# A change to a kernel

A Trainium2 kernel in raw Bass. Each change is traced through the code before it is run; then its result is given, and at the end why.

## The inputs

From the reference program:

~~~python
D_MODEL = 1024
BATCH = 1
SEQ = 512
DEPTH = 1
GRID_W = 64
CTX_LEN = 256
HEAD_DIM = 64
ATTN_HEADS = 8
ATTN_KV_HEADS = 2
GQA_GROUP = ATTN_HEADS // ATTN_KV_HEADS
RET_HEADS = 8
ATTN_WIDTH = ATTN_HEADS * HEAD_DIM
KV_WIDTH = ATTN_KV_HEADS * HEAD_DIM
RET_WIDTH = RET_HEADS * HEAD_DIM
MIX_WIDTH = ATTN_WIDTH + RET_WIDTH
IN_PROJ_WIDTH = ATTN_WIDTH + 2 * KV_WIDTH + 4 * RET_WIDTH
SPLITS = (ATTN_WIDTH, ATTN_WIDTH + KV_WIDTH, ATTN_WIDTH + 2 * KV_WIDTH,
          ATTN_WIDTH + 2 * KV_WIDTH + RET_WIDTH, ATTN_WIDTH + 2 * KV_WIDTH + 2 * RET_WIDTH,
          ATTN_WIDTH + 2 * KV_WIDTH + 3 * RET_WIDTH)
FFN_HIDDEN = -(-8 * D_MODEL // (3 * 256)) * 256
N_MOD = 6
QBLOCK = 128
RET_CHUNK = 128
ROPE_BASE = 10000.0
ATTN_SCALE = HEAD_DIM ** -0.5
EPS = 1e-6
N_MIXERS = 2
N_HY_LAYERS = (DEPTH + N_MIXERS - 1) // N_MIXERS
N_ML_LAYERS = DEPTH // N_MIXERS
SHORT_W = 3
HY_EMB_BANDS = 16
HY_EMB_DIM = 1 + 2 * HY_EMB_BANDS
HY_FILTER_WIDTH = 64
ML_HEADS = 4
def setup_inputs(seed=0):
    out = dict(first_inputs(seed))
    for name, value in second_inputs(seed + 1).items():
        if name != "x":
            out[name + "_2"] = value
    return out
def setup_inputs(seed=0):
    import zlib
    import numpy as np
    out = dict(_drawn_inputs(seed))
    spreads = {}
    factors = {'g_post_mix': 3.685,
     'g_pre_ffn': 2.929,
     'g_post_ffn': 3.753,
     'q_norm_g': 8.0,
     'k_norm_g': 8.0,
     'mod_b_2': 3.708,
     'norm_g_2': 8.0,
     'final_g_2': 19.845,
     'hy_b_in_2': 8.0,
     'hy_sc_b_2': 8.0,
     'hy_f_b1_2': 8.0,
     'hy_f_b2_2': 8.0,
     'hy_f_b3_2': 7.363,
     'hy_freq_2': 8.0,
     'hy_b_out_2': 200.0,
     'ffn_conv_b_2': 58.98}
    for name, (base, spread) in spreads.items():
        noise = np.random.default_rng([zlib.crc32(name.encode()), seed]).standard_normal(out[name].shape)
        drawn = base * np.exp(spread * noise) if base else spread * noise
        out[name] = jnp.asarray(drawn.astype(out[name].dtype))
    for name, factor in factors.items():
        out[name] = (out[name] * factor).astype(out[name].dtype)
    return out
~~~

## The kernel

This version passes the check below. Parts that the changes do not touch are left out, as marked.

~~~python
from contextlib import ExitStack
import numpy as np
import concourse.bass as bass
from concourse import mybir
F32 = mybir.dt.float32
F32R = mybir.dt.float32r
ALU = mybir.AluOpType
ACT = mybir.ActivationFunctionType
P = 128
D = 1024
KT = D // P
L = 512
LC = 256
LA = L + LC
HD = 64
HALF = HD // 2
NPAIR = 4
VW = 3 * HD + 8 * HD
# ... lines 19 to 89 left out
def build(nc, xT, ctxT, cols, mats, w, rope, rdist, crow, mod_x, mod_w, mod_c, posT, fw, fwout, decay, fwd4, inv, out):
    def sb(name, at, shape, dt=F32):
        return nc.alloc_sbuf_tensor_at(name, shape, dt, offset=BASE + at)
    with ExitStack() as stack:
        BASE = (nc.sbuf_base + 63) // 64 * 64
        K = 1024
# ... lines 96 to 112 left out
        o_t = o_ws + 4 * U2 * 4
        o_h = o_t + 20 * K
        H = sb("H", o_h, [P, 2, KT, L], F32R)
        Y = sb("Y", o_h, [P, KT, L])
        o_r = o_h + 32 * K
        assert BASE + o_r + 102 * K <= nc.sbuf_usable_end, (BASE + o_r + 102 * K, nc.sbuf_usable_end)
        sqb = sb("sqb", o_t, [P, 2, L])
        rstd = sb("rstd", o_t + 4 * K, [P, L])
        rstdc = sb("rstdc", o_t + 16 * K, [P, LC])
        accc = sb("accc", o_t + 17 * K, [P, LC])
        tb = sb("tb", o_t + 6 * K, [P, 4, L])
        acc = sb("acc", o_t + 14 * K, [P, L])
        rtmp = sb("rtmp", o_t + 18 * K, [P, L])
# ... lines 126 to 132 left out
        V = sb("V", o_r + 16 * K, [P, LA // P, VW])
        rd = sb("rd", o_r + 16 * K + LA // P * VW * 4, [P, 4, P])
        Dg = sb("Dg", o_r + 16 * K + LA // P * VW * 4, [P, 4, P])
        assert LA // P * VW * 4 + 2 * K <= 19 * K
        ropet = sb("ropet", o_r + 96 * K, [P, 2, L])
        KA = sb("KA", o_r + 35 * K, [P, LA])
        KR = sb("KR", o_r + 38 * K, [P, NPAIR, LA])
        QA = sb("QA", o_r + 50 * K, [P, NPAIR, L])
        QR = sb("QR", o_r + 58 * K, [P, NPAIR, L])
        G = sb("G", o_r + 66 * K, [P, NPAIR, L])
        VT = sb("VT", o_t, [P, 2, LA])
        RU = sb("RU", o_t + 6 * K, [P, 2, LA])
# ... lines 145 to 151 stand in the diff
        Kst = sb("Kst", o_r + 75 * K, [P, 2, LA], F32R)
        K2 = sb("K2", o_r + 81 * K, [P, 2, LA], F32R)
        dtmp = sb("dtmp", o_r + 87 * K, [P, P])
        crow_t = sb("crow_t", o_r + 88 * K, [P, 2, D])
        assert 2 * D * 4 <= 8 * K
        qd = sb("qd", o_r + 92 * K, [P, 2, NPAIR, P])
        sink = sb("sink", o_r + 100 * K, [P, D], mybir.dt.bfloat16)
# ... lines 159 to 167 stand in the diff
                 [sb(f"mfirst{i}", o_r + 24 * K + 4 * K * (i - 8), [P, U1]) for i in range(8, 12)]
        mring = [sb("mring0", o_t + 8 * K, [P, D]), sb("mring1", o_t + 16 * K, [P, D]), sb("mring2", o_r + 96 * K, [P, D])]
        mwin = [sb("mwin0", o_r + 50 * K, [P, D]), sb("mwin1", o_r + 54 * K, [P, D])]
        sink_w = sb("sink_w", o_r + 81 * K, [P, D], mybir.dt.bfloat16)
        Ym = sb("Ym", o_r, [P, KT, L])
        hid = sb("hid", o_r, [P, 2, FT, L], F32R)
        sl = sb("sl", o_t, [P, 2, L])
        hv = sb("hv", o_t + 4 * K, [P, 2, L])
        cva = sb("cva", o_t + 14 * K, [P, 2, ROWS, GRID_W])
# ... lines 177 to 189 left out
        cb_ = sb("cb_", o_t, [P, 2, L + 2])
        ca = sb("ca", o_t + 5 * K, [P, 2, L])
# ... lines 192 to 194 left out
        zp = [zA[:, 0, :], zA[:, 1, :], sb("zp2", o_t + 11 * K, [P, 512]), sb("zp3", o_t + 13 * K, [P, 512])]
        zE = sb("zE", o_t + 15 * K, [P, 2, 512])
        zF = sb("zF", o_r + 84 * K, [P, 2, 512])
        yt = sb("yt", o_t, [P, 2, L])
        yv = sb("yv", o_t + 4 * K, [P, 2, L])
        hyt = sb("hyt", o_t + 16 * K, [P, 2, L])
        centre = sb("centre", o_r + 74 * K, [P, P])
        upw = sb("upw", o_r + 80 * K, [P, 2, 2, U1], F32R)
        PS = stack.enter_context(nc.psum_tensor("PS", [P, 8, 512], F32))
# ... lines 204 to 246 left out
        q_ev, q_sw, q_ss, q_rt, q_done, v_tr, v_ev = (sem("q_ev"), sem("q_sw"), sem("q_ss"), sem("q_rt"),
                                                      sem("q_done"), sem("v_tr"), sem("v_ev"))
        k_tr, k_dec, g_st, s_st = sem("k_tr"), sem("k_dec"), sem("g_st"), sem("s_st")
        s_zero, r_u, r_e, r_dm, r_kd, r_qd = (sem("s_zero"), sem("r_u"), sem("r_e"), sem("r_dm"), sem("r_kd"),
                                              sem("r_qd"))
        r_q, r_s, r_p, r_pv, r_o = sem("r_q"), sem("r_s"), sem("r_p"), sem("r_pv"), sem("r_o")
        a_kh, a_kl, a_qh, a_ql = sem("a_kh"), sem("a_kl"), sem("a_qh"), sem("a_ql")
# ... lines 254 to 258 left out
        g_sq, g_var, g_ln, g_h = sem("g_sq"), sem("g_var"), sem("g_ln"), sem("g_h")
# ... lines 260 to 274 left out
        m_lg, g_rs, g_val, g_gate = sem("m_lg"), sem("g_rs"), sem("g_val"), sem("g_gate")
# ... lines 276 to 278 left out
        NV = 5
        NROPE = 13
        NG = 10
        NQA = 14
        NQR = 18
        def roped(n):
            return NV <= n < NG or n >= NQA
        def rope_count(n):
            return n - NV if n < NG else n - NV - 4
        def normed_head(n):
            return n == NV or NQA <= n < NQR
        def swap_bank(n):
            return 4 + n % 2
        def moved_by_dma(n):
            return roped(n) and n < NQR + 2
        def moved_tile(n):
            return RS[n % 2 + (1 if n >= NQR and n % 2 else 0)]
# ... lines 296 to 306 left out
        def shifted(tap):
            dy, dx = tap // 3 - 1, tap % 3 - 1
            to = (slice(max(0, -dy), ROWS - max(0, dy)), slice(max(0, -dx), GRID_W - max(0, dx)))
            of = (slice(max(0, dy), ROWS - max(0, -dy)), slice(max(0, dx), GRID_W - max(0, -dx)))
# ... lines 311 to 335 left out
        STATES = {1: ((0, 0, 3, None), (1, 3, 6, None)), 2: ((0, 1, 7, 0),), 3: ((1, 2, 3, 3),), 4: ((0, 2, 6, 1),),
                  5: ((0, 3, 3, 2), (1, 1, 6, 2), (1, 0, 7, 1))}
        def head_rows(e):
            return slice(e * HD, (e + 1) * HD), slice((1 - e) * HD, (2 - e) * HD)
        def q_high(t, e):
            return H[:, 0, 2 + e, :] if t % 2 == 0 else QS1[:, 0, e, :]
        def q_low(t, e):
# ... lines 343 to 348 stand in the diff
        def ffn_mods(y):
            first = 5 * (y // 4) + (0, 2, 3, 4)[y % 4]
            return [k for k in range(first, first + (2 if y % 4 == 0 else 1)) if k < MOD_C]
        def first_unit(x):
            return wraw[:, x, 0:U1] if x < RAW else mfirst[x - RAW][:, :]
        def first_landed(eng, x):
            eng.wait_ge(wload[x] if x < RAW else mfirst_on[x - RAW], 16)
        @block.sync
        def _(sp):
# ... lines 358 to 403 left out
            for i in range(22):
# ... lines 405 to 412 left out
                if i == 2:
                    sp.dma_start(ropet[:, :, :], rope).then_inc(s_rope, 16)
# ... lines 415 to 419 left out
            sp.wait_ge(r_q, NPAIR)
# ... lines 421 to 461 left out
        def half_of(i):
            return slice(0, HL) if i < KT else slice(HL, L)
# ... lines 464 to 508 left out
        def _(pe):
# ... lines 510 to 538 left out
            def filter_tile(j):
# ... lines 540 to 544 left out
                for d in range(2):
# ... lines 546 to 548 left out
                    else:
                        half, of = slice(d * HYF, (d + 1) * HYF), (fwo[0:HYF, 0, :] if d == 0 else fdif[HYF:P, :])
# ... lines 551 to 570 left out
            def aux(n):
                if n < NV:
# ... lines 573 to 577 left out
                    for t in range(LA // P):
                        dst = PS[:, 6 + t // 4, (t % 4) * P:(t % 4 + 1) * P]
                        if n == 0:
                            tr = nc.tensor.transpose(dst, VT[:, n % 2, t * P:(t + 1) * P], ident[:, :])
                        else:
                            tr = nc.tensor.matmul(dst, VT[:, n % 2, t * P:(t + 1) * P], centre[:, :], start=True,
                                                  stop=True)
                    tr.then_inc(v_tr, 1)
                elif roped(n):
                    pe.wait_ge(q_ev, n + 1)
                    pe.wait_ge(v_ev, NV)
                    if not moved_by_dma(n):
                        pe.wait_ge(q_rt, 5)
                        nc.tensor.matmul(PS[:, swap_bank(n), :], swap[:, :], RU[:, n % 2, 0:L], start=True,
                                         stop=True).then_inc(q_sw, 1)
                    if normed_head(n):
# ... lines 594 to 596 left out
                        if n == NV:
                            mm = nc.tensor.matmul(PS[:, 6, 0:LC], bones[:, :], SQ[:, L:LA], start=True, stop=True)
                        mm.then_inc(q_ss, 1)
            def key_transposes(i):
                j = KEY_ORDER[i]
                if i == 0:
                    pe.wait_ge(q_done, 5)
                    pe.wait_ge(q_ev, 10)
                if i >= 1:
                    pe.wait_ge(k_dec, i)
                for t in range(NPAIR):
                    tr = nc.tensor.transpose(PS[:, 2, t * P:(t + 1) * P], KR[:, t, j * P:(j + 1) * P],
                                             ident[:, :])
                tr.then_inc(k_tr, 1)
            def key_states(i):
                j = KEY_ORDER[i]
                pe.wait_ge(k_dec, i + 1)
# ... lines 614 to 616 left out
                elif KEY_FREE[i]:
                    pe.wait_ge(s_st, KEY_FREE[i])
                for d, _ in KEY_DECAY[i]:
                    for t in range(NPAIR):
                        mm = nc.tensor.matmul(PS[:, KEY_BANK[i][d], t * P:(t + 1) * P], KD[i % 2][d][:, t * P:(t + 1) * P],
                                              V[:, j, 3 * HD + t * P:3 * HD + (t + 1) * P],
                                              start=i > 1 or i == 0 and t == 0,
                                              stop=i > 1 or i == 1 and t == NPAIR - 1)
                mm.then_inc(g_st, 1)
# ... lines 626 to 631 stand in the diff
                    pe.wait_ge(q_ev, n - 1)
                if n != 1:
                    mm = latent_part(n)
                if n == 0:
                    pe.wait_ge(w_lo, ORD["w_in"] + 2)
                    latent_part(1)
                if n < NCTX:
                    mm = split_matmuls(pe, ORD["w_in"] + n, PS[:, 2 + n % 2, 0:LC], Hc, range(KT), 0, True, True,
                                       (n_h, KT) if n == 0 else None)
                mm.then_inc(w_done, 1)
                if n:
                    aux(n - 1)
                if n in (1, 3, 5):
                    if n == 1:
                        pe.wait_ge(s_feat, 32)
                    filter_layer(n // 2)
                if 11 <= n < 17:
# ... lines 649 to 669 stand in the diff
                    pe.wait_ge(s_st, 8)
                elif t >= 2:
                    pe.wait_ge(g_ln, t - 1)
                for c in range(4):
                    for d in range(2):
# ... lines 675 to 688 stand in the diff
                nc.tensor.matmul(out_bank(t), bones[:, :], gsq[:, t % 2, :], start=True, stop=True).then_inc(g_var, 1)
            def row_max(h, qt):
                t, e, u = h // 2, h % 2, 4 * h + qt
                if u == 0:
                    pe.wait_ge(a_kh, 6)
                if qt == 0:
                    pe.wait_ge(a_zero, h + 1)
# ... lines 696 to 708 stand in the diff
                    nc.tensor.matmul(ps, q_high(t, e)[:, qs], Kst[:, e, a:b], start=True, stop=False)
                    mm = nc.tensor.matmul(ps, q_low(t, e)[:, qs], K2[:, e, a:b], start=False, stop=True)
                mm.then_inc(a_s, 1)
            def shift_row(h):
                pe.wait_ge(a_dg, h + 1)
                if h:
                    pe.wait_ge(a_exp, 6 * h - 1)
                else:
                    pe.wait_ge(r_p, 8)
                nc.tensor.matmul(PS[:, 4, :], ones[:, :], Dg[:, :, :].rearrange("p a b -> p (a b)"), start=True,
                                 stop=True).then_inc(a_row, 1)
            def scores(h, kt):
# ... lines 721 to 725 left out
                ks = slice(kt * P, (kt + 1) * P)
# ... lines 727 to 729 left out
            def values(h, kt):
                v = 6 * h + kt
                pe.wait_ge(a_exp, v + 1)
                if kt == 0:
                    if h < 2:
                        pe.wait_ge(g_ln, 3 + h)
                    else:
# ... lines 737 to 760 stand in the diff
            for h in range(8):
                scores(h, 0)
                scores(h, 1)
                if h < 7:
                    row_max(h + 1, 1)
                for kt in range(2, 6):
                    values(h, kt - 2)
                    scores(h, kt)
                    if h < 7 and kt < 4:
                        row_max(h + 1, kt)
# ... lines 771 to 774 left out
                if h < 6:
                    row_max(h + 2, 0)
# ... lines 777 to 810 left out
            def half_total(half):
                cs, bank = half_of(half * KT), 6 - half
                pe.wait_ge(n_acc, acc_base(6) + 6)
                nc.tensor.matmul(PS[:, bank, 0:HL], ones[:, :], acc[:, cs], start=True, stop=False)
                for n in (6, 7):
# ... lines 816 to 819 left out
                    mm = nc.tensor.matmul(PS[:, bank, 0:HL], ones[:, :], sqb[:, n % 2, cs], start=False, stop=n == 7)
# ... lines 821 to 990 left out
        def _(act):
# ... lines 992 to 1009 left out
            def high(k, kt, dst, shift, n=L):
                wait_tile(act, k, kt)
                SC.activation(dst, tb[:, (k * KT + kt) % 4, 0:n], ACT.Identity, bias=shift).then_inc(n_hi, 1)
# ... lines 1013 to 1057 left out
            def root_of_head(m):
# ... lines 1059 to 1061 left out
                if m == NV:
                    own(SC.activation(RT[:, L:LA], PS[:, 6, 0:LC], ACT.Ln, bias=col("eps")))
                else:
                    act.wait_ge(q_done, rope_count(m))
                own(SC.activation(RT[:, 0:L], PS[:, 5, :], ACT.Ln, bias=col("eps")))
                w_ = LA if m == NV else L
                SC.activation(RT[:, 0:w_], RT[:, 0:w_], ACT.Exp, scale=-0.5).then_inc(q_rt, 1)
            for n in range(22):
# ... lines 1070 to 1076 left out
                if n < NV:
# ... lines 1078 to 1080 left out
                    SC.activation(VT[:, n % 2, L:LA], ctx, ACT.Copy).then_inc(q_ev, 1)
# ... lines 1082 to 1086 left out
                if roped(n) and n - NV >= 2:
                    act.wait_ge(q_done, rope_count(n) - 1)
                if normed_head(n):
                    g = col("k_g") if n == NV else col("q_g")
                    own(SC.activation(SQ[:, 0:L], lat, ACT.Square))
                    if n == NV:
                        own(SC.activation(SQ[:, L:LA], ctx, ACT.Square))
                        own(SC.activation(RU[:, n % 2, L:LA], ctx, ACT.Copy, scale=g))
                    SC.activation(RU[:, n % 2, 0:L], lat, ACT.Copy, scale=g).then_inc(q_ev, 1)
                elif n < NG:
                    own(SC.activation(KR[:, n - 6, L:LA], ctx, ACT.Copy, scale=HD**-0.5))
                    SC.activation(RU[:, n % 2, 0:L], lat, ACT.Copy, scale=HD**-0.5).then_inc(q_ev, 1)
                elif n < NQA:
                    SC.activation(G[:, n - NG, :], lat, ACT.Silu).then_inc(q_ev, 1)
                else:
                    SC.activation(RU[:, n % 2, 0:L], lat, ACT.Copy).then_inc(q_ev, 1)
                if n == 6:
                    filter_sine(2)
                elif n == 15:
                    act.wait_ge(r_u, 1)
                    SC.activation(Dm[:, :, :], Dm[:, :, :], ACT.Exp).then_inc(r_e, 1)
                elif n in (16, 17):
                    act.wait_ge(s_rd, 16)
                    for t in range(NPAIR):
# ... lines 1111 to 1113 left out
                elif n in (18, 19):
                    e = n - 18
                    act.wait_ge(q_done, rope_count(NQR))
# ... lines 1117 to 1122 left out
            def query_high(t):
                if t == 0:
                    act.wait_ge(w_done, ORD["w_in"] + 22)
                elif t == 1:
                    act.wait_ge(r_pv, 8)
                else:
                    act.wait_ge(a_st, 12 * (t - 1))
                for e in range(2):
                    own_rows, _ = head_rows(e)
                    SC.activation(q_high(t, e)[own_rows, :], QA[own_rows, t, :], ACT.Copy).then_inc(a_qh, 1)
            def ret_out(t):
                act.wait_ge(r_pv, 2 * (t + 1))
                if t >= 2:
                    act.wait_ge(g_val, t - 1)
                SC.activation(gsq[:, t % 2, :], out_bank(t), ACT.Square).then_inc(g_sq, 1)
                SC.activation(QR[:, t, :], out_bank(t), ACT.Copy).then_inc(r_o, 1)
            def gn_log(t):
                act.wait_ge(g_var, t + 1)
                SC.activation(gsq[:, t % 2, :], out_bank(t), ACT.Ln, bias=col("eps")).then_inc(g_ln, 1)
            def gn_root(t):
                act.wait_ge(g_ln, t + 1)
                SC.activation(gsq[:, t % 2, :], gsq[:, t % 2, :], ACT.Exp, scale=-0.5).then_inc(g_rs, 1)
            def gn_high(t):
                act.wait_ge(g_val, t + 1)
# ... lines 1147 to 1152 left out
            def exponent(h, kt):
# ... lines 1154 to 1157 left out
                SC.activation(p_tile(v), PS[:, 4 + kt % 2, :], ACT.Exp, scale=HD**-0.5).then_inc(a_exp, 1)
# ... lines 1159 to 1178 left out
            gn_log(1)
            gn_root(1)
            gn_high(0)
            ret_out(2)
            gn_log(2)
            gn_root(2)
            gn_high(1)
# ... lines 1186 to 1191 stand in the diff
                    inverse_sum(h - 1)
                else:
                    gn_log(3)
                    gn_root(3)
                exponent(h, 2)
                if h % 2 == 0 and h < 6:
                    query_high(h // 2 + 1)
# ... lines 1199 to 1280 left out
            def absolute(c):
                cs = slice(c * 512, (c + 1) * 512)
                SC.activation(HP[:, :, cs], HP[:, :, cs], ACT.Abs)
                SC.activation(HM[:, :, cs], HM[:, :, cs], ACT.Abs).then_inc(k_abs, 1)
# ... lines 1285 to 1380 left out
            def half_square(n, half):
                cs = half_of(half * KT)
# ... lines 1383 to 1387 left out
                SC.activation(sqb[:, n % 2, cs], X[:, n, cs], ACT.Square).then_inc(t_sq if half == 0 else n_sq, 1)
            def half_root(half):
                cs = half_of(half * KT)
# ... lines 1391 to 1396 left out
                SC.activation(rtmp[:, cs], PS[:, 6 - half, 0:HL], ACT.Ln, bias=col("eps")).then_inc(rt, 1)
                act.wait_ge(rt, 1 if half == 0 else 7)
                SC.activation(rstd[:, cs], rtmp[:, cs], ACT.Exp, scale=-0.5).then_inc(rs, 1)
# ... lines 1400 to 1470 left out
        def _(pool):
            own = Own(pool, s_pool)
            PL = nc.gpsimd
            def sums(k, n=L, kts=range(KT)):
                for kt in kts:
# ... lines 1476 to 1483 left out
                    else:
                        pool.wait_ge(n_acc, acc_base(k) + kt)
                        PL.tensor_tensor(acc_of(k), acc_of(k), sqb[:, q % 2, 0:n], ALU.add).then_inc(n_acc, 1)
            def half_swap(n):
                pool.wait_ge(q_ev, n + 1)
                if rope_count(n) >= 2:
                    pool.wait_ge(q_done, rope_count(n) - 1)
                if n == NQR + 1:
                    pool.wait_ge(r_qd, 2)
                for block in range(4):
                    to, of = block * HALF, (block ^ 1) * HALF
                    ins = pool.dma_start(moved_tile(n)[to:to + HALF, :], RU[of:of + HALF, n % 2, 0:L])
# ... lines 1496 to 1503 left out
            for h in range(8):
                PL.tensor_scalar(Dm[:, h, :], rd[:, 0, :], der("lg_f", h), None, ALU.mult)
                own(PL.tensor_scalar(dtmp[:, :], rd[:, 1, :], der("lg_b", h), None, ALU.mult))
                ins = PL.tensor_tensor(Dm[:, h, :], Dm[:, h, :], dtmp[:, :], ALU.add)
# ... lines 1508 to 1513 left out
            PL.tensor_tensor(Dm[:, :, :], Dm[:, :, :], ident[:, :].unsqueeze(1).to_broadcast([P, 8, P]),
                             ALU.add).then_inc(r_dm, 1)
            for n in range(NQA + 2, NQR + 2):
                half_swap(n)
            for t in range(NPAIR):
                if t == 0:
                    pool.wait_ge(w_done, ORD["w_in"] + 22)
                elif t == 1:
                    pool.wait_ge(r_pv, 8)
                else:
                    pool.wait_ge(a_st, 12 * (t - 1))
                for e in range(2):
# ... lines 1526 to 1528 left out
                    else:
                        pool.wait_ge(r_dm, 1)
# ... lines 1531 to 1537 left out
        def _(dve):
            own = Own(dve, s_dve)
            VE = nc.vector
            def stt(o, a, s, b, op0=ALU.mult, op1=ALU.add):
# ... lines 1542 to 1550 left out
            def low(k, c, kt, h, shift, n=L):
                dve.wait_ge(n_hi, c + 1)
                stt(h[:, 1, kt, :], tb[:, kt % 4, 0:n], shift, h[:, 0, kt, :].bitcast(F32), ALU.add,
# ... lines 1554 to 1567 left out
            def residual(k, kt):
                wait_tile(dve, k, kt)
                VE.tensor_tensor(X[:, kt, :], X[:, kt, :], tb[:, kt % 4, :], ALU.add).then_inc(n_x, 1)
            def residuals(k, src, gain, kts=range(KT)):
                for kt in kts:
                    wait_tile(dve, k, kt)
                    VE.tensor_tensor(X[:, kt, :], X[:, kt, :], tb[:, kt % 4, :], ALU.add).then_inc(n_x, 1)
                    if kt:
                        scaled(k, src, gain, [kt + 3])
            def first_modulations(m):
                x = MOD_ORDER.index(m)
                first_landed(dve, x)
                for which in range(2):
# ... lines 1581 to 1583 left out
                    VE.tensor_tensor_reduce(sink[:, :], first_unit(x), crow_t[:, which, :], 1.0,
                                            col("b_mod", 2 * m + which), ALU.mult, ALU.add,
                                            dert[:, DER["mod"] + 2 * m + which:DER["mod"] + 2 * m + which + 1]
                                            ).then_inc(a_md, 1)
            def filter_argument(l):
# ... lines 1589 to 1592 left out
                own(VE.tensor_scalar(fa[:, :], PS[0:HYF, 4, :], colt[0:HYF, COL[b]:COL[b] + 1],
                                     colt[0:HYF, COL["freq"]:COL["freq"] + 1], ALU.add, ALU.mult))
                own(VE.tensor_scalar(fk[:, :], fa[:, :], float(1 / TWO_PI), MAGIC, ALU.mult, ALU.add))
# ... lines 1596 to 1620 left out
            own(stt(der("a_mix", 0, KT), mod_pair(1, 0), 1.0, col("g_pre_mix", 0, KT), ALU.add, ALU.mult))
            stt(der("a_ctx", 0, KT), mod_pair(1, 1), 1.0, col("g_pre_mix", 0, KT), ALU.add,
# ... lines 1623 to 1629 left out
            VE.tensor_tensor(der("mod", 0, 2 * MOD_ON_PE), PS[:, 7, 0:2 * MOD_ON_PE], col("b_mod", 0, 2 * MOD_ON_PE),
                             ALU.add).then_inc(m_cols, 1)
# ... lines 1632 to 1640 left out
            VE.memset(V[:, :, HD:2 * HD], 1.0)
            def key_decays(i):
# ... lines 1643 to 1647 left out
                for d, v in KEY_DECAY[i]:
                    ins = VE.tensor_tensor(KD[i % 2][d][:, :].rearrange("p (h n) -> p h n", n=HD),
                                           PS[:, 2, :].rearrange("p (h n) -> p h n", n=HD),
                                           der("kd", 8 * v, 8).unsqueeze(2).to_broadcast([P, 8, HD]), ALU.mult)
                ins.then_inc(k_dec, 1)
            def states(i):
# ... lines 1654 to 1656 left out
                for d, c, bank, prev in STATES[i]:
                    if prev is not None:
                        own(VE.tensor_tensor(S[:, d, c, :, :], S[:, d, prev, :, :],
                                             der("gam", 4 * d, 4).unsqueeze(2).to_broadcast([P, NPAIR, P]), ALU.mult))
                    for e in range(2):
                        rows, _ = head_rows(e)
                        to = S[rows, d, c, :, e * HD:(e + 1) * HD]
                        of = PS[rows, bank, :].rearrange("p (t n) -> p t n", n=P)[:, :, e * HD:(e + 1) * HD]
                        if prev is None:
                            ins = VE.tensor_copy(to, of)
                        else:
                            ins = VE.tensor_tensor(to, of, to, ALU.add)
                        if e == 0:
                            own(ins)
                    ins.then_inc(s_st, 1)
                    state_count[0] += 1
                    dve.wait_ge(s_st, state_count[0])
            state_count = [0]
            def key_low(e):
                rows, other = head_rows(e)
                dve.wait_ge(a_kh, e + 1)
# ... lines 1678 to 1683 stand in the diff
                if t >= 2:
                    dve.wait_ge(r_pv, 2 * (t - 1))
                for d in range(2):
                    ins = VE.tensor_tensor(QFB[:, t % 2, d, :].rearrange("p (c n) -> p c n", n=P),
                                           QR[:, t, :].rearrange("p (c n) -> p c n", n=P),
                                           qd[:, d, t, :].unsqueeze(1).to_broadcast([P, 4, P]), ALU.mult)
                ins.then_inc(r_q, 1)
            def modulation_row(m):
# ... lines 1692 to 1700 left out
                    unit = wraw[:, g % RAW, 0:U1]
                else:
                    dve.wait_ge(mload[k % MRING], 16 * (k // MRING + 1))
                    unit = mring[k % MRING][:, :]
                if m < MODU:
                    to, bias, which = dert[:, DER["mod"] + 2 * m:DER["mod"] + 2 * m + 1], col("b_mod", 2 * m), 0
                else:
# ... lines 1708 to 1713 stand in the diff
                    split_lo(dve, "w_in", n + 2)
                m = n - 1
                if 0 <= m < NV:
                    dve.wait_ge(v_tr, m + 1)
                    moved = PS[:, 6:8, :].rearrange("p a b -> p (a b)")[:, 0:LA]
                    if m == 0:
                        for e in range(2):
                            ins = VE.tensor_copy(V[:, :, 2 * e * HD:(2 * e + 1) * HD],
                                                 moved.rearrange("p (t d) -> p t d", d=P)[:, :, e * HD:(e + 1) * HD])
                        ins.then_inc(v_ev, 1)
                    else:
                        VE.tensor_copy(V[:, :, 3 * HD + (m - 1) * P:3 * HD + m * P],
                                       moved.rearrange("p (t d) -> p t d", d=P)).then_inc(v_ev, 1)
                elif m >= 0 and roped(m):
                    normed_q = normed_head(m)
                    dst = (KA[:, 0:L] if m == NV else KR[:, m - 6, 0:L] if m < NG else QA[:, m - NQA, :] if m < NQR
                           else QR[:, m - NQR, :])
                    if moved_by_dma(m):
                        dve.wait_ge(q_mv[m % 2], 64 * move_count(m))
                        swapped = moved_tile(m)[:, :]
                    else:
                        dve.wait_ge(q_sw, m - NQR - 1)
# ... lines 1736 to 1747 stand in the diff
                        VE.tensor_tensor(dst, dst, RT[:, 0:L], ALU.mult).then_inc(q_done, 1)
                if n in (2, 4, 6):
                    filter_argument(n // 2 - 1)
                if 1 <= n <= MOD_W:
                    modulation_row(15 + n)
                if 11 <= n < 17:
# ... lines 1754 to 1773 stand in the diff
                    dve.wait_ge(a_qh, 2 * t + e + 1)
                    VE.tensor_copy(q_high(t, e)[other, :], QA[rows, t, :])
                    VE.tensor_tensor(q_low(t, e)[rows, :], QA[rows, t, :], q_high(t, e)[rows, :].bitcast(F32),
                                     ALU.subtract).then_inc(a_ql, 1)
            def att_max(h, qt):
                u = 4 * h + qt
                dve.wait_ge(a_s, u + 1)
                b = 2 * (qt % 2)
                VE.tensor_reduce(der("mx", u), PS[:, b:b + 2, :].rearrange("p a b -> p (a b)")[:, 0:LA],
                                 mybir.AxisListType.X, ALU.max).then_inc(a_mx, 1)
            def att_diagonal(h):
# ... lines 1785 to 1787 left out
                else:
                    dve.wait_ge(r_qd, 2)
                    dve.wait_ge(r_dm, 1)
                stt(Dg[:, :, :], ident[:, :].unsqueeze(1).to_broadcast([P, 4, P]), -float(D),
                    der("mx", 4 * h, 4).unsqueeze(2).to_broadcast([P, 4, P]), ALU.mult, ALU.mult).then_inc(a_dg, 1)
            def shift_low(h):
                t, e = h // 2, h % 2
                first = (1 - e) * HD + 32
                rows = slice(first, first + 32)
                dve.wait_ge(a_mh, h + 1)
                VE.tensor_tensor(q_low(t, e)[rows, :], PS[rows, 4, :], q_low(t, e)[rows, :].bitcast(F32),
                                 ALU.subtract).then_inc(a_ml, 1)
            def att_scale(h):
                t, e = h // 2, h % 2
                rows, _ = head_rows(e)
                dve.wait_ge(a_r, h + 1)
                VE.tensor_tensor(R[rows, t % 2, :], PS[rows, 6 + h % 2, :], R[rows, t % 2, :], ALU.mult).then_inc(a_o, 1)
# ... lines 1805 to 1808 left out
            def gn_gate(t):
                dve.wait_ge(r_o, t + 1)
                VE.tensor_tensor(G[:, t, :], G[:, t, :], QR[:, t, :], ALU.mult).then_inc(g_gate, 1)
            def gn_scale(t):
                dve.wait_ge(g_gate, t + 1)
                dve.wait_ge(g_rs, t + 1)
                VE.tensor_tensor(G[:, t, :], G[:, t, :], gsq[:, t % 2, :], ALU.mult).then_inc(g_val, 1)
            def gn_low(t):
                dve.wait_ge(g_hi, t + 1)
# ... lines 1818 to 1843 stand in the diff
            gn_gate(2)
            gn_low(1)
            shift_low(0)
            dve.wait_ge(crow_on, 1)
            att_max(1, 0)
            for h in range(8):
                if h == 0:
                    gn_scale(2)
                    gn_gate(3)
                else:
                    att_scale(h - 1)
                if h < 7:
                    att_max(h + 1, 1)
                if h == 0:
                    gn_scale(3)
# ... lines 1859 to 1861 left out
                if h < 7:
                    att_max(h + 1, 2)
                    att_max(h + 1, 3)
                    att_diagonal(h + 1)
                if h % 2 == 0 and h < 6:
                    query_low(h // 2 + 1, 0)
# ... lines 1868 to 1871 left out
                if h < 6:
                    att_max(h + 2, 0)
                if h % 2 == 0 and h < 6:
                    query_low(h // 2 + 1, 1)
# ... lines 1876 to 1889 left out
            stt(der("a_ffn", 0, KT), mod_pair(4, 0), 1.0, col("g_pre_ffn", 0, KT), ALU.add,
# ... lines 1891 to 1919 left out
            def filter_weights():
                dve.wait_ge(s_hyc, 32)
                own(VE.tensor_tensor(fdif[HYF:P, :], fwo[0:HYF, 0, :], fwo[0:HYF, 1, :], ALU.subtract))
                own(VE.tensor_tensor(fwo[0:HYF, 0, :], fwo[0:HYF, 0, :], fwo[0:HYF, 1, :], ALU.add))
# ... lines 1924 to 1940 left out
            own(stt(der("a_hy", 0, KT), der("mod2", KT, KT), 1.0, col("g_hy", 0, KT), ALU.add, ALU.mult))
            own(VE.tensor_tensor(der("p_hy", 0, KT), der("mod2", 2 * KT, KT), col("hy_b_out", 0, KT), ALU.mult))
            stt(der("a_ffn2", 0, KT), der("mod2", 4 * KT, KT), 1.0, col("g_ffn2", 0, KT), ALU.add,
                ALU.mult).then_inc(m_gain, 1)
            def filters(j):
                c, t, b = j // 4, j % 4, filter_bank(j)
                cs = slice(c * 512, (c + 1) * 512)
# ... lines 1948 to 1952 left out
                VE.tensor_tensor(HP[:, t, cs], PS[:, b, :], dect[:, c, t, :], ALU.mult)
                VE.tensor_tensor(HM[:, t, cs], PS[:, b + 1, :], dect[:, c, t, :], ALU.mult).then_inc(k_hp, 1)
            middle = colt[:, COL["hy_sc_w"] + 1:COL["hy_sc_w"] + 9 * KT:3]
            own(VE.tensor_tensor(der("mx", 0, 3 * KT), middle, col("hy_b_in", 0, 3 * KT), ALU.mult))
            own(VE.tensor_tensor(der("mx", 0, 3 * KT), der("mx", 0, 3 * KT), col("hy_sc_b", 0, 3 * KT), ALU.add))
            def lows_5(kts):
                lows(5, 3 * KT, H, lambda kt: mod2_col(0, kt), X, "a_hy", kts)
            def filter_spectra(c, step):
                s, t = KS[:, c, :, :, :], kT[c]
                if step == 0:
                    dve.wait_ge(k_e, 8 * (c + 1))
                    own(VE.tensor_tensor(t[:, :, :], s[:, 0, :, :], s[:, 1, :, :], ALU.subtract))
                    own(VE.tensor_tensor(s[:, 0, :, :], s[:, 0, :, :], s[:, 1, :, :], ALU.add))
                elif step == 1:
                    own(VE.tensor_tensor(s[:, 1, :, :], s[:, 0, :, :], s[:, 2, :, :], ALU.add))
                    own(VE.tensor_tensor(s[:, 0, :, :], s[:, 0, :, :], s[:, 2, :, :], ALU.subtract))
                else:
                    own(VE.tensor_tensor(s[:, 2, :, :], t[:, :, :], s[:, 3, :, :], ALU.add))
# ... lines 1971 to 1975 left out
            def add_squares(kts):
                for kt in kts:
# ... lines 1978 to 1982 left out
                    else:
                        dve.wait_ge(n_acc, acc_base(5) + kt)
                        VE.tensor_tensor(acc[:, :], acc[:, :], sqb[:, q % 2, :], ALU.add).then_inc(n_acc, 1)
# ... lines 1986 to 2000 left out
            def magnitudes(c):
                cs = slice(c * 512, (c + 1) * 512)
                dve.wait_ge(k_abs, c + 1)
                VE.tensor_tensor(HP[:, :, cs], HP[:, :, cs], HM[:, :, cs], ALU.max).then_inc(k_max, 1)
            def class_sums(c):
                cs = slice(c * 512, (c + 1) * 512)
                dve.wait_ge(k_max, c + 1)
                own(VE.tensor_tensor(HP[:, 0:2, cs], HP[:, 0:2, cs], HP[:, 2:4, cs], ALU.add))
                VE.tensor_tensor(absum[:, cs], HP[:, 0, cs], HP[:, 1, cs], ALU.add).then_inc(k_sum, 1)
# ... lines 2010 to 2020 left out
            def z_fold_even(c):
                dve.wait_ge(z_e, 4 * c + 2)
                dve.wait_ge(z_f, 8 * c + 6)
                own(VE.tensor_tensor(zs[:, 0:2, :], zE[:, :, :], PS[:, 4:6, :], ALU.add))
                VE.tensor_tensor(zE[:, :, :], zE[:, :, :], PS[:, 4:6, :], ALU.subtract).then_inc(z_b, 1)
                dve.wait_ge(z_b, 3 * c + 1)
            def z_fold_odd(c):
                dve.wait_ge(z_e, 4 * c + 4)
                dve.wait_ge(z_f, 8 * c + 8)
                own(VE.tensor_tensor(zA[:, :, :], zF[:, :, :], PS[:, 2:4, :], ALU.add))
# ... lines 2031 to 2033 left out
            def z_sums(c, f):
                if f == 0:
                    own(VE.tensor_tensor(zs[:, 2:4, :], zs[:, 0:2, :], zA[:, :, :], ALU.subtract))
                    own(VE.tensor_tensor(zs[:, 0:2, :], zs[:, 0:2, :], zA[:, :, :], ALU.add))
                else:
                    for part in range(2):
                        VE.tensor_tensor(zs[:, part, :], zE[:, part, :], zF[:, 1 - part, :], ALU.add)
# ... lines 2041 to 2043 left out
            def z_products(k, d):
# ... lines 2045 to 2053 left out
                own(VE.tensor_tensor(z_re, z_re, z_im, ALU.add))
            def z_final(k):
                to = [spectrum(k // 2, k % 2, part) for part in range(4)]
                VE.tensor_tensor(to[0], zp[0][:, :], zp[2][:, :], ALU.add)
                VE.tensor_tensor(to[2], zp[0][:, :], zp[2][:, :], ALU.subtract)
                VE.tensor_tensor(to[1], zs[:, 0, :], zs[:, 2, :], ALU.add)
# ... lines 2060 to 2118 left out
            for n in range(6):
                split_lo(dve, "hy_out", n + 2)
                dve.wait_ge(o_ev, n + 1)
                VE.tensor_tensor(X[:, n, :], X[:, n, :], hyt[:, n % 2, :], ALU.add).then_inc(n_x, 1)
            split_lo(dve, "up", 0)
            def half_residual(n, half):
                cs = half_of(half * KT)
                dve.wait_ge(o_ev, n + 1 + 2 * half)
                VE.tensor_tensor(X[:, n, cs], X[:, n, cs], hyt[:, n % 2, cs],
                                 ALU.add).then_inc(t_x if half == 0 else n_x, 1)
# ... lines 2129 to 2136 left out
            def half_low(i):
                dve.wait_ge(n_hi, 4 * KT + i + 1)
                stt(H[:, 1, i % KT, half_of(i)], tb[:, i % 4, 0:HL], mod2_col(3, i % KT),
                    H[:, 0, i % KT, half_of(i)].bitcast(F32), ALU.add, ALU.subtract).then_inc(n_h, 1)
# ... lines 2141 to 2213 left out
def tables():
# ... lines 2215 to 2218 left out
    m[1] = (i[:, None] // HD == i[None, :] // HD) / f32(HD)
    m[2] = i[:, None] == (i[None, :] // HD) * HD + (i[None, :] + HALF) % HD
    m[3] = np.eye(P)
    n_freq = HD // 4
# ... lines 2223 to 2227 left out
    sign = np.where(i % HD < HALF, -1.0, 1.0).astype(f32)[:, None]
# ... lines 2229 to 2243 left out
    mm = np.arange(256)
# ... lines 2245 to 2266 left out
def kernel(**a):
# ... lines 2268 to 2270 left out
    heads = np.concatenate([np.arange(HD) + HD * h for t in range(4) for h in (t, 4 + t)])
# ... lines 2272 to 2282 left out
    rows = np.concatenate([rows_of(a["w_mod"][0])[16:], rows_of(a["mod_w_2"][0])])
    rows_a = rows_of(a["w_mod"][0])
    first = np.stack([mod1[m] if m < MOD_ON_PE else rows_a[m] for m in MOD_ORDER])
    weights = dict(
        mod_a=first[:RAW], mod_b=rows[MOD_W:MOD_B], w_in=units(w_in, order),
# ... lines 2288 to 2295 left out
    parts = dict(
# ... lines 2297 to 2306 left out
        dec_p=np.concatenate([np.repeat(a["ret_decay_" + n][0].reshape(NPAIR, 2), HD, 1).T for n in ("fwd", "bwd")], 1),
# ... lines 2308 to 2320 left out
    arrays = dict(xT=tiles(a["x"]), ctxT=tiles(a["ctx"]), cols=cols, fw=fw, mod_x=first[RAW:], mod_w=rows[:MOD_W], mod_c=rows[MOD_B:],
# ... lines 2322 to 2334 left out
~~~

## The check

Each version is built for the chip and then run in the instruction-level simulator with its race detector on. The run must end, and the outputs must be finite and agree with the reference within bounds. A version can fail by a data race, a semaphore race, a deadlock, NaN or inf, wrong values, a read of memory that it has not written, or a refusal by the build. The simulator fills memory that was never written with NaN and refuses most reads of bytes that still belong to an earlier tile.

## Change 1, to the kernel above

~~~diff
--- before.py
+++ after.py
@@ -145,7 +145,7 @@
         SQ = sb("SQ", o_r + 75 * K, [P, LA])
         RT = sb("RT", o_r + 78 * K, [P, LA])
         RS = [sb("RS0", o_r + 100 * K, [P, L]), sb("RS1", o_r + 84 * K, [P, L]), sb("RS2", o_r + 16 * K + LA // P * VW * 4, [P, L])]
-        RM = sb("RM", o_t + 18 * K, [P, L])
+        RM = [sb("RM0", o_t + 18 * K, [P, L]), sb("RM1", o_r + 16 * K + LA // P * VW * 4, [P, L])]
         S = sb("S", o_r, [P, 2, 4, NPAIR, P])
         QS1 = sb("QS1", o_r, [P, 2, 2, L], F32R)
         R = sb("R", o_r + 8 * K, [P, 2, L])
@@ -159,9 +159,9 @@
         KD = [[sb("KD00", o_t, [P, 512]), sb("KD01", o_t + 2 * K, [P, 512])],
               [sb("KD10", o_t + 4 * K, [P, 512]), sb("KD11", o_t + 16 * K, [P, 512])]]
         QFB = sb("QFB", o_t, [P, 2, 2, L])
-        pr = sb("pr", o_t + 8 * K, [P, 2, L])
+        pr = sb("pr", o_t + 16 * K, [P, 2, L])
         Dm = sb("Dm", o_t + 12 * K, [P, 8, P])
-        gsq = sb("gsq", o_t + 16 * K, [P, 2, L])
+        gsq = sb("gsq", o_t + 8 * K, [P, 2, L])
         PA = sb("PA", o_r + 38 * K, [P, 6, L])
         PB = sb("PB", o_t, [P, 6, L])
         mfirst = [sb(f"mfirst{i}", o_h + 4 * K * i, [P, U1]) for i in range(8)] + \
@@ -343,6 +343,8 @@
             return H[:, 1, 2 + e, :] if t % 2 == 0 else QS1[:, 1, e, :]
         def p_tile(v):
             return PA[:, v % 12, :] if v % 12 < 6 else PB[:, v % 12 - 6, :]
+        def inner_bank(h):
+            return 2 + h if h < 2 else 4 + h % 2
         def out_bank(t):
             return PS[:, 6 + t % 2, :]
         MOD_LEAD = 4
@@ -626,6 +628,22 @@
             def latent_part(n):
                 return split_matmuls(pe, ORD["w_in"] + n, PS[:, n % 2, :], H, range(KT), 0, True, True,
                                      (n_h, 0) if n == 0 else None)
+            def inner(t):
+                if t == 0:
+                    pe.wait_ge(s_st, 8)
+                    pe.wait_ge(k_dec, 6)
+                elif t == 1:
+                    pe.wait_ge(q_done, NROPE)
+                else:
+                    pe.wait_ge(r_p, 2 * t)
+                pe.wait_ge(q_done, rope_count(NQR + t) + 1)
+                for c in range(4):
+                    for e in range(2):
+                        rows, cs = slice(e * HD, (e + 1) * HD), slice(c * P, (c + 1) * P)
+                        mm = nc.tensor.matmul(PS[:, inner_bank(2 * t + e), cs], KR[rows, t, cs], QR[rows, t, cs],
+                                              start=True, stop=True)
+                        if c == 3:
+                            mm.then_inc(r_s, 1)
             for n in range(22):
                 pe.wait_ge(w_lo, ORD["w_in"] + n + 1)
                 if n >= 2:
@@ -649,21 +667,9 @@
                     key_transposes(n - 11)
                 if 12 <= n < 18:
                     key_states(n - 12)
+                if n == 20:
+                    inner(0)
             aux(21)
-            def inner(h):
-                t, lo = h // 2, h % 2 * HD
-                if h == 0:
-                    pe.wait_ge(q_done, NROPE - 1)
-                elif h == 1:
-                    pe.wait_ge(q_done, NROPE)
-                else:
-                    pe.wait_ge(r_p, h - 1)
-                if h % 2 == 0:
-                    pe.wait_ge(q_done, rope_count(NQR + t) + 1)
-                for c in range(4):
-                    mm = nc.tensor.matmul(PS[:, 4 + h % 2, c * P:(c + 1) * P], KR[lo:lo + HD, t, c * P:(c + 1) * P],
-                                          QR[lo:lo + HD, t, c * P:(c + 1) * P], start=True, stop=True)
-                mm.then_inc(r_s, 1)
             def inter(t):
                 pe.wait_ge(r_q, t + 1)
                 if t == 0:
@@ -675,14 +681,15 @@
                         nc.tensor.matmul(PS[:, 6 + t % 2, c * P:(c + 1) * P], S[:, d, c, t, :],
                                          QFB[:, t % 2, d, c * P:(c + 1) * P], start=c == 0 and d == 0, stop=False)
             def inner_values(t):
-                for e in range(2):
-                    h = 2 * t + e
-                    pe.wait_ge(r_p, h + 1)
-                    for c in range(4):
+                pe.wait_ge(r_p, 2 * (t + 1))
+                for c in range(4):
+                    for e in range(2):
+                        h = 2 * t + e
                         mm = nc.tensor.matmul(PS[e * HD:(e + 1) * HD, 6 + t % 2, c * P:(c + 1) * P],
                                               V[:, c, 3 * HD + h * HD:3 * HD + (h + 1) * HD],
-                                              pr[:, h % 2, c * P:(c + 1) * P], start=False, stop=c == 3)
-                    mm.then_inc(r_pv, 1)
+                                              pr[:, e, c * P:(c + 1) * P], start=False, stop=c == 3)
+                        if c == 3:
+                            mm.then_inc(r_pv, 1)
             def gn_variance(t):
                 pe.wait_ge(g_sq, t + 1)
                 pe.wait_ge(r_o, t + 1)
@@ -696,13 +703,14 @@
                     pe.wait_ge(a_ql, h + 1)
                     pe.wait_ge(a_qh, h + 1)
                 if u == 0:
-                    pe.wait_ge(a_kl, 2)
+                    pe.wait_ge(a_kl, 1)
                     pe.wait_ge(q_ev, 22)
                 elif u == 1:
-                    pe.wait_ge(s_st, 8)
-                    pe.wait_ge(k_dec, 6)
+                    pe.wait_ge(r_p, 2)
                 else:
                     pe.wait_ge(a_mx, u - 1)
+                if u == 4:
+                    pe.wait_ge(a_kl, 2)
                 qs = slice(qt * P, (qt + 1) * P)
                 for a, b, bank in ((0, L, 0), (L, LA, 1)):
                     ps = PS[:, 2 * (qt % 2) + bank, 0:b - a]
@@ -737,24 +745,24 @@
                         pe.wait_ge(a_o, h - 1)
                 nc.tensor.matmul(out_bank(h), V[:, kt, h % 2 * HD:h % 2 * HD + P], p_tile(v), start=kt == 0,
                                  stop=kt == 5).then_inc(a_pv, 1)
-            inner(0)
             inter(0)
+            inner_values(0)
             inner(1)
+            inter(1)
+            gn_variance(0)
+            inner_values(1)
             inner(2)
-            inner_values(0)
+            row_max(0, 0)
+            inter(2)
+            gn_variance(1)
+            inner_values(2)
             inner(3)
-            row_max(0, 0)
-            for t in range(1, NPAIR):
-                inter(t)
-                gn_variance(t - 1)
-                if t < 3:
-                    inner(2 * t + 2)
-                    inner_values(t)
-                    inner(2 * t + 3)
-                    row_max(0, t)
-                else:
-                    row_max(0, t)
-                    inner_values(t)
+            row_max(0, 1)
+            inter(3)
+            row_max(0, 2)
+            gn_variance(2)
+            inner_values(3)
+            row_max(0, 3)
             shift_row(0)
             gn_variance(3)
             row_max(1, 0)
@@ -1186,6 +1194,8 @@
             ret_out(3)
             shift_high(0)
             for h in range(8):
+                if h == 1:
+                    act.wait_ge(g_val, 4)
                 exponent(h, 0)
                 exponent(h, 1)
                 if h:
@@ -1678,6 +1688,7 @@
                 VE.tensor_tensor(Kst[other, e, :], KA[rows, :], Kst[rows, e, :].bitcast(F32),
                                  ALU.subtract).then_inc(a_kl, 1)
             def query_decay(t):
+                dve.wait_ge(q_done, rope_count(NQR + t) + 1)
                 if t == 0:
                     dve.wait_ge(r_qd, 2)
                     dve.wait_ge(g_st, 6)
@@ -1708,6 +1719,15 @@
                     to, bias, which = der("mod2", m - MODU), col("b_mod2", m - MODU), 1
                 VE.tensor_tensor_reduce((sink_w if m - 16 < MOD_W else sink)[:, :], unit, crow_t[:, which, :], 1.0, bias, ALU.mult, ALU.add,
                                         to).then_inc(m_rd, 1)
+            def ret_decay(h):
+                dve.wait_ge(r_s, h + 1)
+                if h == 0:
+                    dve.wait_ge(r_dm, 1)
+                if h >= 2:
+                    dve.wait_ge(r_pv, h - 1)
+                VE.tensor_tensor(pr[:, h % 2, :].rearrange("p (c n) -> p c n", n=P),
+                                 PS[:, inner_bank(h), :].rearrange("p (c n) -> p c n", n=P),
+                                 Dm[:, h, :].unsqueeze(1).to_broadcast([P, 4, P]), ALU.mult).then_inc(r_p, 1)
             dve.wait_ge(s_rope, 16)
             for n in range(23):
                 if n + 2 < 22:
@@ -1736,12 +1756,13 @@
                         swapped = PS[:, swap_bank(m), :]
                     if m > NV:
                         dve.wait_ge(q_done, rope_count(m))
-                    VE.tensor_tensor(RM[:, :], RU[:, m % 2, 0:L], ropet[:, 0, :], ALU.mult)
+                    rm = RM[m >= NQR + 2][:, :]
+                    VE.tensor_tensor(rm, RU[:, m % 2, 0:L], ropet[:, 0, :], ALU.mult)
                     own(VE.tensor_tensor(dst, swapped, ropet[:, 1, :], ALU.mult))
                     if not normed_q:
-                        VE.tensor_tensor(dst, dst, RM[:, :], ALU.add).then_inc(q_done, 1)
+                        VE.tensor_tensor(dst, dst, rm, ALU.add).then_inc(q_done, 1)
                     else:
-                        own(VE.tensor_tensor(dst, dst, RM[:, :], ALU.add))
+                        own(VE.tensor_tensor(dst, dst, rm, ALU.add))
                         dve.wait_ge(q_rt, 1 if m == NV else m - NQA + 2)
                         if m == NV:
                             own(VE.tensor_tensor(KA[:, L:LA], RU[:, m % 2, L:LA], RT[:, L:LA], ALU.mult))
@@ -1754,20 +1775,13 @@
                     key_decays(n - 11)
                 if 13 <= n < 18:
                     states(n - 12)
-                if n == 20:
+                if n == 19:
                     query_decay(0)
+                elif n == 20:
+                    ret_decay(0)
+                    dve.wait_ge(q_done, rope_count(NQR + 1) + 1)
+                    ret_decay(1)
                     key_low(0)
-                elif n == 21:
-                    key_low(1)
-            def ret_decay(h):
-                dve.wait_ge(r_s, h + 1)
-                if h == 0:
-                    dve.wait_ge(r_dm, 1)
-                if h >= 2:
-                    dve.wait_ge(r_pv, h - 1)
-                VE.tensor_tensor(pr[:, h % 2, :].rearrange("p (c n) -> p c n", n=P),
-                                 PS[:, 4 + h % 2, :].rearrange("p (c n) -> p c n", n=P),
-                                 Dm[:, h, :].unsqueeze(1).to_broadcast([P, 4, P]), ALU.mult).then_inc(r_p, 1)
             def query_low(t, *only):
                 for e in only or range(2):
                     rows, other = head_rows(e)
@@ -1818,26 +1832,25 @@
                 VE.tensor_tensor(H[:, 1, 4 + t, :], G[:, t, :], H[:, 0, 4 + t, :].bitcast(F32),
                                  ALU.subtract).then_inc(g_h, 1)
             mod_next = iter(range(16 + MOD_W, 16 + MOD_B))
-            ret_decay(0)
             query_decay(1)
-            ret_decay(1)
+            ret_decay(2)
+            ret_decay(3)
             query_low(0, 0)
-            ret_decay(2)
-            query_low(0, 1)
-            ret_decay(3)
-            att_max(0, 0)
             query_decay(2)
-            gn_gate(0)
             ret_decay(4)
             ret_decay(5)
-            att_max(0, 1)
+            att_max(0, 0)
+            gn_gate(0)
             query_decay(3)
+            query_low(0, 1)
             gn_scale(0)
-            gn_gate(1)
             ret_decay(6)
             ret_decay(7)
+            att_max(0, 1)
+            gn_gate(1)
+            gn_scale(1)
+            key_low(1)
             att_max(0, 2)
-            gn_scale(1)
             gn_low(0)
             att_max(0, 3)
             att_diagonal(0)
~~~

### Trace

1. Hunks in order.
 - RM becomes a pair: RM0 at o_t+18K, RM1 at o_r+16K+16896 B (the bytes of RS2, rd and Dg).
 - `pr` moves from o_t+8K to o_t+16K, and `gsq` from o_t+16K to o_t+8K.
 - New `inner_bank(h)`: 2, 3, 4, 5, 4, 5, 4, 5.
 - `inner(t)` now does two heads. `inner(0)` runs in the PE loop at n == 20. Semaphores s_st, k_dec, q_done, r_p, r_s.
 - `inner_values` interleaves e inside c; r_p and r_pv.
 - `row_max` waits: a_kl 1 at u 0, r_p 2 at u 1, a_kl 2 at u 4.
 - PE sequence after the loop is reordered.
 - ACT waits `g_val, 4` at h == 1.
 - `query_decay` waits q_done. `ret_decay` is defined earlier and reads `inner_bank`.
 - DVE: RM selection `RM[m >= NQR + 2]`; query_decay(0) at n 19; ret_decay(0), (1) and key_low(0) at n 20; the tail is reordered and key_low(1) moves late.

2. Map of o_t, in KiB. QFB 0-8 (slot 1 at 4-8). RU is [P, 2, 768] fp32 at 6, so RU[0] is 6-9 and RU[1] is 9-12. New gsq[0] is 8-10 and gsq[1] 10-12. Dm 12-16. New pr[0] 16-18, pr[1] 18-20. RM0 18-20. KD11 16-18. PB 0-12.

3. RM1. It is used for m = 20, 21. RS2 is read for m = 19 (`RS[n % 2 + 1]`), on DVE, and that result is finished before m = 20, which waits `q_done, rope_count(m)` = 11. rd's readers: ACT's qd work finishes before `pool.wait_ge(r_qd, 2)` for half_swap(19), and Pool's Dm work is covered by r_dm, which ret_decay(0) waits for before m = 20. Dg is written in att_diagonal, after query_decay(3) waits q_done 13. This closes.

4. pr against KD11 and RM0. ret_decay(0) follows query_decay(0), which waits `g_st, 6`, so the KD11 reads are over. ret_decay(1) writes 18-20; RM0's last reader is the m = 19 add, and `dve.wait_ge(q_done, rope_count(NQR + 1) + 1)` = 11 names it. This closes.

5. Does PE hang at n == 20? inner(0) waits s_st 8 (STATES gives 2+1+1+1+3 = 8, all by DVE n = 17), k_dec 6 (n = 16) and q_done 10 (m = 18, DVE n = 19). None needs later PE work. At DVE n = 20, ret_decay(0) needs r_s 1 and r_dm 1, ret_decay(1) r_s 2; inner(0) gives both r_s counts. w_lo 22 for PE n = 21 comes from DVE n = 19. No cycle.

6. Banks. Banks 2 and 3 held key transposes and states; k_dec 6 and s_st 8 free them. inner(1) writes 4 and 5, where the swaps of m = 20 and 21 stand, and waits q_done 13. inner(2) waits r_p 4, inner(3) r_p 6. row_max u = 1 takes banks 2 and 3 after r_p 2. The two heads of one c go to different banks, so the row tiles do not share a bank. inner_values writes partitions 0-63 and 64-127 of one bank from full-height operands: column tiles in separate quadrants, and only inter's first matmul clears bits. These close.

7. Tail order. PE: inter(1) needs r_q 2; inner_values(1) r_p 4, after ret_decay(2), (3), which need r_s 3, 4 from inner(1) and r_pv 1, 2. inter(2) needs r_q 3 and g_ln 1; inner_values(2) r_p 6; row_max(0,1) r_p 2; inter(3) r_q 4 and g_ln 2; row_max(0,2) a_mx 1; inner_values(3) r_p 8; row_max(0,3) a_mx 2. DVE issues the matching producers in that order, and gn_scale(1) supplies g_val 2 for gn_high(1) and ret_out(3). No cycle is visible.

8. key_low(1) late. Head 0 reads only e = 0 operands, so a_kl 1 suffices; head 1 starts at u = 4 with a_kl 2. Closes.

9. QFB against RU. query_decay(1) writes 4-8, over RU[0] 6-8, last used for m = 20. DVE waited q_sw 1 and q_done 12 while handling m = 21. Closes.

10. gsq against PB. Head 1's PB[4], PB[5] at 8-12 are written by ACT; the new `act.wait_ge(g_val, 4)` places all gsq reads by gn_scale before. Closes.

11. gsq against RU[1]. First writer: `SC.activation(gsq[:, t % 2, :], out_bank(t), ACT.Square)` in ret_out(0), 8-10 KiB. RU[1] columns 0:512 are 9-11 KiB, so 9-10 KiB is shared. The last reader of RU[1] is m = 21: the PE swap in aux(21), and on DVE `VE.tensor_tensor(rm, RU[:, m % 2, 0:L], ropet[:, 0, :], ALU.mult)` at n = 22. Does anything put that DVE read before ret_out(0)?
 - ret_out(0) waits only `r_pv, 2`. At t = 0 the g_val wait is skipped.
 - r_pv 2 comes from inner_values(0). PE has passed aux(21) by then, and the Trainium skill (TensorE: Matmul & The Clock Gate) says matmuls complete in program order, so the swap's read is safe.
 - PE's waits before it: inter(0) has r_q 1 (DVE n = 19) and s_st 8; inner_values(0) has r_p 2 (DVE n = 20). The highest q_done PE waited for is 10. The wait for 13 stands in inner(1), after inner_values(0).
 - ACT's own q_done wait at n = 21 is `rope_count(n) - 1` = 11, so m = 19. query_high(0) waits w_done, a PE count.
 So DVE can still be in key_low(0) or m = 20 when ACT is allowed to write. The read at n = 22 is ordered with nothing on ACT's side.

12. Was this ordered before? Formerly inner(1) waited `q_done, NROPE` before inner_values(0), so r_pv 2 implied m = 21 finished; and gsq stood at 16-20 KiB, off RU. Both conditions are gone. ret_out(1) needs r_pv 4, behind inner(1) and q_done 13, so gsq[1] is safe; only gsq[0] of ret_out(0) is exposed.

13. Could an unseen line close it? ACT's lines 1159 to 1178 are left out and probably hold the calls of query_high(0) and ret_out(0). A q_done 13 wait there would order the pair, but the former version had no visible need of one. The printed body of ret_out contains none.

14. Timing. PE has 32 fp32 matmuls of inter(0) and 8 of inner_values(0) to do after aux(21), so DVE may usually read first. That would leave values right, but the order is not enforced, and the Trainium skill (architecture page) treats the engines as independent processors joined only by semaphores.

15. Weighing. Banks, counts, key_low, PB and RM1 all close. The one open pair is ACT's gsq[:, 0] write over RU[:, 1] against DVE's m = 21 read, with no semaphore path through r_pv 2. The forecast is that the race detector reports a data race in SBUF; the remaining doubt is the left-out ACT lines.

Verdict before the run: it fails with a data race (chance of passing: 23 in 100).

### Result

The version failed with a data race.

~~~text
RaceCondition: Single-core race (core 0)
WRITE(gsq_109) without proper synchronization with prior op READ(RU_85) which is DVE instruction #237, but this WRITE is only synchronized with DVE instructions through #232.
Prior Instruction I-7457 : DVE TensorTensor wait:S[q_done]>=12 out=[dt.float32@RM1_92_set:[[512, 128], [1, 512]]] in=[dt.float32@RU_85_set+768:[[1536, 128], [1, 512]], dt.float32@ropet_78_set:[[1024, 128], [1, 512]]] op=AluOpType.mult 
Current Instruction I-5516 : ACT Activation wait:S[r_pv]>=2 out=[dt.float32@gsq_109_set:[[1024, 128], [1, 512]]] in=[dt.float32@PS_set+3072:[[4096, 128], [1, 512]], 0, 1, 0] func=ActivationFunctionType.Square  update:S[g_sq]++1
~~~

## Trying a fix

Step 11 found it. I-5516 is the `Square` of `ret_out(0)`, waiting r_pv 2; I-7457, DVE #237, reads `RU_85_set+768` into RM1 for m = 21, while ACT is ordered only through #232. ACT must await q_done 13; `ret_out(0)` is the first overwriter, so the wait belongs there.

~~~diff
--- before.py
+++ after.py
@@ -1140,4 +1140,6 @@
                     SC.activation(q_high(t, e)[own_rows, :], QA[own_rows, t, :], ACT.Copy).then_inc(a_qh, 1)
             def ret_out(t):
+                if t == 0:
+                    act.wait_ge(q_done, NROPE)
                 act.wait_ge(r_pv, 2 * (t + 1))
                 if t >= 2:
~~~

The thirteenth q_done comes from the last DVE operation of m = 21, after its read of RU[1], so the `Square` can no longer overtake it. DVE needs only q_sw 2 and earlier ACT work to get there, so no wait cycle is visible. Later gsq writes on ACT inherit the order. The main doubt is a second overlap that this race hid, likely in left-out lines around the moved `pr` and `gsq`. Chance of passing: 82 in 100.

The patched version passed the check.

The run confirms that the wait for `q_done` 13 closes the reported race, and that this race hid no second failure that the check finds; the patched version was not run on a chip. It cures the fault. It gives up overlap between `ret_out(0)` and the rest of m = 21 on DVE. "DVE needs only q_sw 2 and earlier ACT work" is false: on the way, `ret_decay(0)` also waits for `r_s` from PE and `r_dm` from Pool.

## Why change 1 failed

The rule is the Trainium skill's architecture page: engines run independently and synchronize only through semaphores. Before the change two things protected these lines: `gsq` stood clear of `RU`, and `inner(1)`, with its wait for `NROPE`, preceded `inner_values(0)`. The change removed both. A chip could overwrite `RU` before DVE reads it; how often is not run.

The trace in hindsight. Step 11 decided it, naming the exact pair and the missing order; step 12 gave the earlier protection rightly.

Step 7 says "DVE issues the matching producers in that order": `att_max(0, 0)`, which gives a_mx 1, stands before `query_decay(3)`, which gives r_q 4, while PE needs r_q 4 first. Its finding of no cycle stands, since `row_max(0, 0)`, which `att_max(0, 0)` waits for, precedes `inter(3)` on PE.

Step 9 says "DVE waited q_sw 1 and q_done 12 while handling m = 21": for m = 21 the `q_sw` wait is `m - NQR - 1` = 2, and 1 belongs to m = 20; its closing stands.

Step 14 says "32 fp32 matmuls of inter(0)": the loops over four `c` and two `d` give 8.

Step 13 rested on left-out ACT lines. The message settles that doubt: this write is ordered only through DVE instruction #232, short of #237. The patched version, with that order supplied, passed.

To carry over. When a buffer moves onto bytes that another buffer uses, or work moves past a wait that ordered it, trace the first write at the new place back to the old buffer's last read on every engine. Check that what the writer waits for is ordered after that read, directly or through another engine.
